# A change to a kernel

A Trainium2 kernel in raw Bass. Each change is traced through the code before it is run; then its result is given, and at the end why.

## The inputs

From the reference program:

~~~python
D_MODEL = 1024
BATCH = 1
SEQ = 2048
DEPTH = 2
DEC_BATCH = 8
DEC_SEQ = 1
PAST_LEN = 4096
PAGE_SIZE = 128
HEAD_DIM = 64
GROUP_W = D_MODEL // 4
CONV_W = GROUP_W
CONV_K = 3
RWKV_W = GROUP_W
RWKV_HEADS = RWKV_W // HEAD_DIM
LORA_W = 64
LORA_A = 64
RWKV_SHIFT_W = 3 * RWKV_W + LORA_W + LORA_A
MLA_HEADS = GROUP_W // HEAD_DIM
Q_RANK = 256
KV_RANK = 128
NOPE_DIM = 64
ROPE_DIM = 32
V_DIM = HEAD_DIM
MLA_W = MLA_HEADS * V_DIM
N_MEM = 256
MEM_HEADS = 4
MEM_W = MEM_HEADS * HEAD_DIM
D_MIX = CONV_W + RWKV_W + MLA_W + MEM_W
IN_SPLITS = (CONV_W, CONV_W, CONV_W, CONV_W, RWKV_SHIFT_W, RWKV_W, Q_RANK, KV_RANK, ROPE_DIM, MLA_W, MEM_W, MEM_W)
D_IN = 4 * CONV_W + RWKV_SHIFT_W + RWKV_W + Q_RANK + KV_RANK + ROPE_DIM + MLA_W + 2 * MEM_W
RWKV_SPLITS = (RWKV_W, RWKV_W, RWKV_W, LORA_W, LORA_A)
Q_BLOCK = 128
RMS_EPS = 1e-6
LNX_EPS = 64e-5
ROPE_BASE = 10000.0
DECAY_SCALE = 0.6065306597
MLA_SCALE = (NOPE_DIM + ROPE_DIM) ** -0.5
NEG_INF = -1e30
~~~

The reference program's inputs, by name, type and shape:

~~~text
x_prompt: float32 [1, 2048, 1024]
x_sample: float32 [8, 1, 1024]
cache_ckv: float32 [2, 320, 128, 128]
cache_krope: float32 [2, 320, 128, 32]
cache_mem_k: float32 [2, 8, 256, 4, 64]
cache_mem_v: float32 [2, 8, 256, 4, 64]
state_conv: float32 [2, 8, 2, 256]
state_rwkv_shift: float32 [2, 8, 896]
state_rwkv: float32 [2, 8, 4, 64, 64]
page_table: int32 [8, 32]
mem_prompt: float32 [1, 256, 1024]
pre_norm_g: float32 [2, 1024]
post_norm_g: float32 [2, 1024]
w_in: float32 [2, 1024, 3360]
w_out: float32 [2, 1024, 1024]
conv_w: float32 [2, 3, 256]
rwkv_mu: float32 [2, 896]
rwkv_w0: float32 [2, 256]
rwkv_w2: float32 [2, 64, 256]
rwkv_a0: float32 [2, 256]
rwkv_a2: float32 [2, 64, 256]
rwkv_k_k: float32 [2, 256]
rwkv_k_a: float32 [2, 256]
rwkv_r_k: float32 [2, 4, 64]
rwkv_lnx_g: float32 [2, 256]
rwkv_lnx_b: float32 [2, 256]
mla_q_norm_g: float32 [2, 256]
mla_w_uq: float32 [2, 256, 384]
mla_kv_norm_g: float32 [2, 128]
mla_w_uk: float32 [2, 128, 4, 64]
mla_w_uv: float32 [2, 128, 4, 64]
mem_norm_g: float32 [2, 1024]
w_mem_k: float32 [2, 1024, 256]
w_mem_v: float32 [2, 1024, 256]
~~~

## The kernel

This version passes the check below. Parts that the changes do not touch are left out, as marked.

~~~python
from contextlib import ExitStack
import concourse.bass as bass
import numpy as np
from concourse import mybir
F32 = mybir.dt.float32
BF16 = mybir.dt.bfloat16
I32 = mybir.dt.int32
ALU = mybir.AluOpType
ACT = mybir.ActivationFunctionType
AX = mybir.AxisListType.X
MULT, ADD, SUB, POW, MAX, MIN = ALU.mult, ALU.add, ALU.subtract, ALU.pow, ALU.max, ALU.min
P = 128
D = 1024
KD = D // P
L = 2
S = 2048
NS = 8
T = 256
NB = S // T
IT = NB + 1
C = 64
HD = 64
NH = 4
PAST, PAGE, NPHYS = 4096, 128, 320
NPG = PAST // PAGE
R, RD, NOPE = 128, 32, 64
NM = 256
# ... lines 28 to 47 left out
VECS = [("conv", 6), ("mu", 7), ("w0", 2), ("a0", 2), ("kk", 2), ("ka", 2), ("rk", 2),
        ("lg", 2), ("lb", 2), ("qn", 2), ("kn", 1), ("mn", 8)]
VOFF, _o = {}, 0
for _n, _c in VECS:
    VOFF[_n] = _o
    _o += _c
NVEC = _o
# ... lines 55 to 97 left out
    def __init__(self, l, block, m=None, e=None):
        self.m, self.e = m, e
        self.l, self.block, self.prompt = l, block, block is not None
        self.px = l * IT + block + 1 if self.prompt else l * IT
# ... lines 102 to 110 left out
        self.last = self.prompt and block + 1 == NB
        self.bank = 0 if self.last else 4
        self.fast = bool(block)
        self.fp = l * (NB - 1) + block - 1 if self.fast else None
class Sig:
    def __init__(self, ctx, nc, name, n, base=0):
        self.h, self.n, self.base = ctx.enter_context(nc.semaphore(name)), n, base
    def at(self, it, k):
        return it * self.n + (k + self.base)
def build_program(nc, a):
    ctx = ExitStack()
    with ctx:
# ... lines 123 to 125 left out
        def sig(name, n, base=0):
            s = Sig(ctx, nc, name, n, base)
            if base:
                begun.append(s)
            return s
# ... lines 131 to 134 left out
        hT = sb("hT", [P, KD, T + NS])
        sproj = sb("sproj", [P, NTILES, NS])
        mix = sb("mix", [P, 8, T])
        pr = sb("pr", [P, 7, T + 1])
# ... lines 139 to 145 left out
        kv = sb("kv", [P, 8192 + 4096])
        memKT = sb("memKT", [P, 2, NM])
        memV = sb("memV", [P, 2, 256])
        wuq = sb("wuq", [P, 2, NH, P])
        wukn = sb("wukn", [P, 256])
        wukT = sb("wukT", [64, NH, R])
        wuv = sb("wuv", [P, 256])
        w2a2 = sb("w2a2", [P, 256])
        vecrow = sb("vecrow", [NVEC, P])
        vec = sb("vec", [P, NVEC])
        postg = sb("postg", [P, D])
        cs = sb("cs", [NOPE + RD, 2, T])
        xin = sb("xin", [P, 2, D])
        st = sb("st", [P, 48]); xsum = sb("xsum", [P, 16])
# ... lines 160 to 175 left out
        shs = sb("shs", [P, 7, NS]); cvs = sb("cvs", [P, 2, NS, 2]); raw = sb("raw", [P, 7, NS])
# ... lines 177 to 179 left out
        smix = sb("smix", [P, 8, NS]); sck = sb("sck", [P, NS]); smq = sb("smq", [P, 2, NS])
# ... lines 181 to 185 left out
        PP = [ctx.enter_context(nc.psum_tensor(f"bank{i}", [P, 512], F32)) for i in range(8)]
# ... lines 187 to 191 left out
        xn = swaa[:, :, :].rearrange("p a t -> p (a t)")
# ... lines 193 to 216 left out
        junk = mix[:, :, :].rearrange("p k t -> p (k t)")
        Q96f = Q96[:, :, :].rearrange("p h t -> p (h t)")
        fst = Q96f[:, 0:5 * P]
        shn = Q96f[0:NS, 0:896]
        cvn = qr[0:2 * NS, 0, :]
        memx = hT[:, :, :].rearrange("p k t -> p (k t)")[:, 0:2 * D].rearrange("p (j d) -> p j d", j=2)
        xfirst = kv[:, 4096:6144].rearrange("p (j d) -> p j d", j=2)
        memT = kv[:, 8192:10240].rearrange("p (k n) -> p k n", k=KD)
# ... lines 225 to 242 left out
        woutd = [wout[:, 0, :], wout[:, 1, :]] + [winf[:, i * D:(i + 1) * D] for i in range(4)] \
# ... lines 244 to 248 left out
        def small(o, k, rows=slice(0, P)):
# ... lines 250 to 257 left out
        ssab = kv[:, 7680 + 424:7680 + 440]
        cko, krs = kv[0:NS, 5632:5760], kv[0:NS, 5760:5792]
        T1f, T2f, T3f = (t[:, :, :].rearrange("p a t -> p (a t)") for t in (T1, T2, T3))
        def K(name, n=None, m=P):
            w = dict(CONSTS)[name] if n is None else n
            return cst[0:m, COFF[name]:COFF[name] + w]
        def V(name, i=0, n=1):
            return vec[:, VOFF[name] + i:VOFF[name] + i + n]
        def mx(B):
            return mix if B.prompt else smix
        ident, bones, ones = K("ident"), K("bones"), K("ones")
# ... lines 269 to 272 left out
        s_const = sig("const_loaded", 0)
        s_lvl = sig("layer_vectors_loaded", 16 * (len(VECS) + 1))
        s_lw = sig("layer_weights_loaded", 16 * 9)
        s_mtl = sig("memory_tokens_loaded", 16)
# ... lines 277 to 285 stand in the diff
        s_fp = sig("prompt_states_turned", 1)
        s_fpr = sig("prompt_states_read", 1)
        s_x = sig("x_loaded", 64)
        s_xf = sig("first_rows", 16)
# ... lines 290 to 293 left out
        s_xn = sig("x_normalised", 2, base=1)
        s_xt = sig("x_transposed", 2)
        s_hT = sig("h_ready", 2)
# ... lines 297 to 380 left out
        s_od = sig("residual_stored", 16, base=1)
# ... lines 382 to 417 left out
        def prompt_rows(l, tok):
            rows = xres[l, tok:tok + T, :] if l else a["x_prompt"][0, tok:tok + T, :]
            return rows.rearrange("(t p) d -> p t d", p=P)
# ... lines 421 to 426 stand in the diff
                    body(Block(l, m * 2 + e, m, e), m, e)
        def sample_values(p):
            return PP[6][:, 2 * P + p * NS:2 * P + (p + 1) * NS]
# ... lines 430 to 445 left out
        @blk.sync
        def _(sp):
            for s in begun:
# ... lines 449 to 476 stand in the diff
                sp.dma_start(wm[:, :, 256:512], a["w_mem_v"][sl].rearrange("a (k p) n -> p (a k) n", p=P)).then_inc(s_mw.h, 16)
                if l:
                    sp.wait_ge(s_od.h, s_od.at((l - 1) * IT + 1, 0))
                sp.dma_start(xfirst, prompt_rows(l, 0)).then_inc(s_xf.h, 16)
            for l in range(L):
                sl = bass.ds(l, 1)
                count = [0]
                def put(dst, src):
                    sp.dma_start(dst, src).then_inc(s_lw.h, 16)
# ... lines 486 to 492 stand in the diff
                        sp.sem_inc(s_x.h, 64)
                    rows = xres[l, tok:tok + T, :] if l else a["x_prompt"][0, tok:tok + T, :]
                    for g in range(4):
# ... lines 496 to 506 stand in the diff
                    sp.dma_start(gain[32 * g:32 * g + 32, :], a["pre_norm_g"][sl, 256 * g:256 * g + 256].broadcast_to([32, 256])).then_inc(s_scs.h, 16)
                put(postg[:, :], a["post_norm_g"][sl, :].broadcast_to([P, D]))
                for t in range(2):
                    put(wuq[:, t, :, 0:96], a["mla_w_uq"][sl, t * P:(t + 1) * P, :].rearrange("a p (h n) -> (a p) h n", n=96))
                put(wukn[:, :], a["mla_w_uk"][sl].rearrange("a r h d -> (a r) (h d)"))
# ... lines 512 to 515 left out
                put(shn[:, :], a["state_rwkv_shift"][sl].rearrange("a b c -> (a b) c"))
                put(cvn[:, :], a["state_conv"][sl].rearrange("a b k c -> (a b k) c"))
                assert count[0] == s_lw.n
                def block(B):
                    rope_rows(B)
                    for g in range(2 if B.block else 0, NG):
# ... lines 522 to 529 left out
                        if g == 6 and B.turns:
                            sp.wait_ge(s_od.h, s_od.at(B.ot, 0))
# ... lines 532 to 543 left out
                def repack(i):
                    c = GROUPS[TILES[PAIRS[i]][0]][1]
                    rows = a["w_in"][l, :, c:c + P].rearrange("(p k) n -> p k n", k=KD)
                    sp.dma_start(wfast[l, i, :, 0:2 * 512].rearrange("p (k n) -> p k n", n=P), rows).then_inc(s_wst[0].h, 16)
                    rows = a["w_in"][l, :, c + P:c + 2 * P].rearrange("(p k) n -> p k n", k=KD)[:, KD // 2:KD, :]
                    sp.dma_start(wfast[l, i, :, 3 * 512:4 * 512].rearrange("p (k n) -> p k n", n=P), rows).then_inc(s_wst[1].h, 16)
                def rope_rows(B):
                    tok, n = B.tok, B.n
                    sp.wait_ge(s_kvd.h, s_kvd.at(B.it, 0))
                    for p in (0, NOPE):
                        sp.dma_start(cs[p:p + RD, :, 0:n], csd[:, :, bass.ds(tok, n)].rearrange("c p t -> p c t")).then_inc(s_cs.h, 16)
                def store_rows(ot, tok):
                    sp.wait_ge(s_of.h, s_of.at(ot, 1))
                    o = xres[l + 1:l + 2, bass.ds(tok, T), :].rearrange("a (t p) d -> p (a t) d", p=P)
                    sp.dma_start(o, xin[:, :, :]).then_inc(s_od.h, 16)
# ... lines 559 to 563 left out
                def in_weights(ip, g):
# ... lines 565 to 574 left out
                    src = a["w_in"][sl, :, c0:c0 + w].rearrange("a (p k) n -> p (a k) n", k=KD)
                    for k0, k1 in ([(0, KD)] if c0 else [(1, KD), (0, 1)]):
                        sp.dma_start(win2[g % 2][:, k0:k1, 0:w], src[:, k0:k1, :]).then_inc(s_wi[g % 2].h, 16)
# ... lines 578 to 593 left out
                def out_weights(it, ip, i):
# ... lines 595 to 606 left out
                    sp.dma_start(woutd[i] if last else woutq[i % 4], a["w_out"][sl, k * P:(k + 1) * P, :].rearrange("a p n -> (a p) n")).then_inc(s_wo[i % 4].h, 16)
                def prompt_block(B, m, e):
# ... lines 609 to 620 left out
                    if B.turns:
                        sp.wait_ge(s_xn.h, s_xn.at(B.px + 1, 2))
                    else:
                        sp.wait_ge(s_od.h, s_od.at(B.ot, 0))
# ... lines 625 to 628 left out
                    if B.block == 0:
                        sp.wait_ge(s_mem["kvr"].h, s_mem["kvr"].at(l, 1))
# ... lines 631 to 663 left out
                sp.wait_ge(s_od.h, s_od.at(B.ot, 0))
                sp.dma_start(xin[0:NS, 0, :], sample_rows(l)).then_inc(s_xl.h, 16)
            sp.wait_ge(s_od.h, L * IT * s_od.n + 1)
# ... lines 667 to 670 left out
            sp.wait_ge(s_mem["out"].h, L * s_mem["out"].n + 1)
        @blk.tensor
        def _(pe):
            def mm(out, lhsT, rhs, start=True, stop=True):
                return pe.matmul(out, lhsT, rhs, start=start, stop=stop, skip_group_check=True)
            def tr(out, in_, w):
                return pe.transpose(out, in_, ident[0:w, 0:w])
            def turn_vectors(l):
                pe.wait_ge(s_lvl.h, s_lvl.at(l, s_lvl.n))
                mm(PP[7][:, 0:NVEC], vecrow[:, :], ident[0:NVEC, 0:NVEC]).then_inc(s_vt.h, 1)
            def turn_memory(l):
                for j in range(2):
                    pe.wait_ge(s_mem["xn"].h, s_mem["xn"].at(l, j + 1))
                    for dt in range(KD):
# ... lines 685 to 696 stand in the diff
            def tile(B, t, k0=0, k1=KD):
# ... lines 698 to 703 stand in the diff
                        pe.wait_ge(s_kc.h, s_kc.at(B.ip, 1))
                    if B.fast and t in (7, 8):
                        pe.wait_ge(s_pp.h, s_pp.at(B.fp, 2))
                    elif B.fast and t in (17, 18):
# ... lines 708 to 720 left out
                if f == 64:
                    for k in range(KD):
# ... lines 723 to 837 left out
            def key_norms(B):
                pe.wait_ge(s_sq.h, s_sq.at(B.it, 1))
                mm(halves(6, B.n), bones, T2[:, :, 0:B.n]).then_inc(s_sqd.h, 1)
# ... lines 841 to 844 left out
            def bonus(B):
                pe.wait_ge(s_sq.h, s_sq.at(B.it, 3))
                mm(halves(3, B.n), bones, T2[:, :, 0:B.n]).then_inc(s_sqd.h, 1)
# ... lines 848 to 981 left out
            def attention(B, l, m, e):
# ... lines 983 to 1019 left out
                if B.turns:
                    pe.wait_ge(s_ss.h, s_ss.at(B.px + 1, 1))
                    mm(PP[4][:, 0:8], K("rep"), xsum[:, 0:8]).then_inc(s_xt.h, 2)
# ... lines 1023 to 1080 left out
            def group_norm(B, part):
                if part == 0:
# ... lines 1083 to 1086 left out
                    mm(halves(2, B.n), bones, yy[:, :, 0:B.n]).then_inc(s_lm.h, 1)
                else:
                    pe.wait_ge(s_lc.h, s_lc.at(B.it, 1))
                    mm(halves(2, B.n), bones, T2[:, :, 0:B.n]).then_inc(s_lv.h, 1)
            def project_out(B):
# ... lines 1092 to 1096 left out
                for i0, k in enumerate(OUT_ORDER):
                    if k == 6:
                        pe.wait_ge(s_mix.h, s_mix.at(B.ot, 1))
                    if B.prompt:
                        pe.wait_ge(s_wo[i0 % 4].h, s_wo[i0 % 4].at(B.ip, 16 * (i0 // 4 + 1)))
                    if B.prompt:
                        sample_step(B, i0)
                    wo = woutq[i0 % 4] if B.prompt and not B.last else woutd[i0]
                    if k == 2 and B.prompt:
                        pe.wait_ge(s_lvr.h, s_lvr.at(B.it, 1))
                    for j in range(B.tiles):
                        for i in range(2):
                            last = mm(PP[B.bank + 2 * j + i][0:w, :], mx(B)[:, k, j * P:j * P + w], wo[:, i * 512:(i + 1) * 512],
                                      i0 == 0, i0 == KD - 1)
                    last.then_inc(s_wou.h, 1)
                    if B.last and i0 < 7:
                        decode(B.unit + 1, i0 + 1)
            def project_sample(B, i0, halves):
                k = OUT_ORDER[i0]
# ... lines 1116 to 1122 stand in the diff
            def prompt_states(l):
                tr(PP[6][0:7, 0:P], halo[:, :], P)
                for p in range(2):
                    tr(PP[6][0:2, P + p * P:P + (p + 1) * P], u[:, p, 0:2], P)
                    last = tr(PP[7][0:HD, p * P:(p + 1) * P], BD[:, p, :], P)
                last.then_inc(s_fp.h, 1)
            def sample_step(B, i0):
                l = B.l
                if B.block == 0:
                    if i0 == 1:
# ... lines 1133 to 1136 left out
                    elif i0 == 3:
                        pe.wait_ge(s_sdv.h, s_sdv.at(l, SDV["normed"]))
                        for h in range(NH):
                            for t in range(2):
                                mm(PP[1][:, h * NS:(h + 1) * NS], wuq[:, t, h, :], sqd[:, t, :], t == 0, t == 1)
                        tr(PP[1][0:NS, P:2 * P], sck[:, :], P)
                        tr(PP[1][0:NS, 2 * P:2 * P + RD], skrr, RD).then_inc(s_spe.h, 1)
# ... lines 1144 to 1187 left out
            def decode(n, slot):
# ... lines 1189 to 1202 left out
                def rotary(half):
                    if half == 0:
                        if b < NS - 1:
                            pe.wait_ge(s_of.h, s_of.at(n // NS * IT + b + 1, 0))
# ... lines 1207 to 1257 left out
                elif slot == 7:
                    pe.wait_ge(s_dsr.h, s_dsr.at(n, 1))
                    for half in range(2):
                        last = tr(PP[6][:, half * P:(half + 1) * P], dS[:, half * P:(half + 1) * P], P)
                    last.then_inc(s_dst.h, 1)
                elif slot == 8:
                    pe.wait_ge(s_dm1.h, s_dm1.at(n, 1))
                    tr(PP[7][0:8, 384:512], sd[:, 0:8], P).then_inc(s_dmt.h, 1)
# ... lines 1266 to 1272 left out
                    mm(PP[7][:, 0:NH], dav4[:, :], K("sel")).then_inc(s_dvt.h, 1)
            pe.wait_ge(s_const.h, 32)
            for l in range(L):
                if l == 0:
# ... lines 1277 to 1307 stand in the diff
                    rwkv_chunks(B)
                    attention(B, l, m, e)
                    attention_out(B)
# ... lines 1311 to 1333 left out
        def _(v):
            def drain():
                v.drain()
            def scalars(ap, n):
                return ap.unsqueeze(2).broadcast_to([ap.shape[0], ap.shape[1], n])
# ... lines 1339 to 1341 left out
            def read_vectors(l):
                v.wait_ge(s_vt.h, s_vt.at(l, 1))
                v.tensor_copy(vec[:, :], PP[7][:, 0:NVEC]).then_inc(s_vr.h, 1)
                drain()
            def normalise_memory(l):
                for j in range(2):
                    v.wait_ge(s_mem["ss"].h, s_mem["ss"].at(l, j + 1))
                    last = v.tensor_scalar(st[:, 4 + j:5 + j], st[:, j:j + 1], 1.0 / D, EPS, MULT, ADD)
                    inverse_roots(s_mem["pw"], s_mem["pr"], last, l, j + 1)
                    v.tensor_scalar(memx[:, j, :], memx[:, j, :], st[:, 4 + j:5 + j], None, MULT).then_inc(s_mem["xn"].h, 1)
            def halves(bank, n, parts=P):
                return PP[bank][0:parts, :].rearrange("p (a t) -> p a t", a=2)[:, :, 0:n]
# ... lines 1354 to 1361 stand in the diff
                if k == 0:
                    v.wait_ge(s_scs.h, s_scs.at(B.l, 112))
                    v.wait_ge(s_xr.h, s_xr.at(B.px + 1, 2))
                v.scalar_tensor_tensor(xq[:, k, :], xq[:, k, :], xsum[:, 8 + k:9 + k], gain[:, :], MULT, MULT)
            def turn_rows(B, k0, k1):
                if k0 == 0:
                    v.wait_ge(s_pj.h, s_pj.at(B.ip, NTILES))
                for k in range(k0, k1):
                    last = v.transpose(hT[:, :, 32 * k:32 * k + 32], xq[:, k, :].rearrange("p (i k) -> p k i", k=KD))
                if k1 == 8:
                    last.then_inc(s_hT.h, 2)
                    drain()
                    v.tensor_copy(st[:, 47:48], st[:, 46:47]).then_inc(s_xn.h, 2)
            def token_sums(B):
                h = [[hT[:, a * 4:(a + 1) * 4, j * P:(j + 1) * P] for j in range(2)] for a in range(2)]
# ... lines 1377 to 1397 left out
            def shift(B, a0, a1, seen):
# ... lines 1399 to 1408 left out
                v.tensor_tensor(d, d, scalars(V("mu", a0, a1 - a0), n), MULT)
                drain()
                v.tensor_tensor(cur, cur, d, ADD)
                v.tensor_copy(pr[:, a0:a1, 0:1], halo[:, a0:a1].unsqueeze(2)).then_inc(s_shift.h, 1)
                drain()
            def bonus(B):
                n = B.n
                v.wait_ge(s_sqd.h, s_sqd.at(B.it, 3))
                v.tensor_tensor(bon[:, :, 0:n], halves(3, n), pr[:, 4:6, 1:1 + n], MULT).then_inc(s_bor.h, 1)
            def rwkv_prepare(B):
# ... lines 1419 to 1425 left out
                v.tensor_tensor(t1, kx, scalars(V("kk", 0, 2), n), MULT)
# ... lines 1427 to 1467 left out
                    v.tensor_scalar(T2[:, p, 0:n], aa[:, p, 0:n], -1.0, V("ka", p), ADD, MULT)
# ... lines 1469 to 1473 left out
                v.tensor_tensor(t2, t2, scalars(V("rk", 0, 2), n), MULT).then_inc(s_sq.h, 1)
# ... lines 1475 to 1491 left out
                v.scalar_tensor_tensor(ckr[:, 0:n], ckr[:, 0:n], V("kn"), sqn[:, 0, 0:n], MULT, MULT)
                for t in range(2):
                    last = v.scalar_tensor_tensor(qd[:, t, 0:n], qd[:, t, 0:n], V("qn", t), sqn[:, 1, 0:n], MULT, MULT)
# ... lines 1495 to 1498 left out
                    v.tensor_scalar(T3[:, p, 0:n], taps[p][0], V("conv", p), None, MULT)
                    drain()
                    v.scalar_tensor_tensor(T3[:, p, 0:n], taps[p][1], V("conv", 2 + p), T3[:, p, 0:n], MULT, ADD)
                    drain()
                    v.scalar_tensor_tensor(T3[:, p, 0:n], u[:, p, 2:2 + n], V("conv", 4 + p), T3[:, p, 0:n], MULT, ADD)
# ... lines 1504 to 1623 left out
            def variance(B):
                n = B.n
                v.wait_ge(s_lv.h, s_lv.at(B.it, 1))
                v.tensor_scalar(T1[:, :, 0:n], halves(2, n), 1.0 / HD, LN_EPS, MULT, ADD).then_inc(s_rw.h, 1)
# ... lines 1628 to 1634 left out
                    v.tensor_scalar(yy[:, p, 0:n], yy[:, p, 0:n], V("lg", p), V("lb", p), MULT, ADD)
# ... lines 1636 to 1639 left out
            def attention(B, l, m, e):
                n0, n = steps_before(l, m, e), 8 * (m + 1)
                def masked_max(c):
                    row, kc, _, _, _ = chunk_of(c, m)
                    w, bank = chunk_width(B, c, m), PP[score_bank(c)]
# ... lines 1645 to 1673 left out
            def gate_attention(B):
                n = B.n
                v.wait_ge(s_uv.h, s_uv.at(B.ot, 1))
                if B.prompt:
# ... lines 1678 to 1680 left out
                    v.tensor_tensor(x, x, halves(5, n), MULT).then_inc(s_uvr.h, 1)
                    return
                for p in range(2):
                    v.scalar_tensor_tensor(smix[:, 4 + p, 0:n], smix[:, 4 + p, 0:n], 0.5, sample_values(p), MULT, MULT)
            def memory_max(B, j):
                top, neg, _, _ = mst[j]
                v.wait_ge(s_ms.h, s_ms.at(B.ip, j + 1))
                for h in range(2):
                    v.tensor_reduce(top[:, 2 * h:2 * h + 2], halves(6 * j + h, T), AX, MAX)
# ... lines 1690 to 1695 left out
                drain()
                v.tensor_tensor(Pm[j], Pm[j], scalars(inv, T), MULT).then_inc(s_mn.h, 1)
            def memory_out(B):
                v.wait_ge(s_mo.h, s_mo.at(B.ip, 1))
# ... lines 1700 to 1705 stand in the diff
                    r = st[0:w, 32 + j:33 + j]
                    v.tensor_tensor(r, st[0:w, 8 + 2 * j:9 + 2 * j], st[0:w, 9 + 2 * j:10 + 2 * j], ADD)
                    drain()
                    last = v.tensor_scalar(r, r, 1.0 / D, EPS, MULT, ADD)
                    k = 2 // B.tiles
# ... lines 1711 to 1717 stand in the diff
                    last = v.tensor_tensor(xin[0:w, j, :], xin[0:w, j, :], xn[0:w, :], ADD)
                    if j == B.tiles - 1:
                        last.then_inc(s_of.h, 1)
                    drain()
            def sample_latents(B, scaled):
# ... lines 1723 to 1736 left out
                v.scalar_tensor_tensor(sck[:, :], sproj[:, 7, :], V("kn"), sinv[:, 0, :], MULT, MULT)
                for t in range(2):
                    last = v.scalar_tensor_tensor(sqd[:, t, :], sproj[:, 9 + t, :], V("qn", t), sinv[:, 1, :], MULT, MULT)
# ... lines 1740 to 1755 left out
                src = PP[1][:, 0:32].rearrange("p (h b) -> p b h", h=NH)
# ... lines 1757 to 1760 left out
            def sample_prepare(B, scaled):
# ... lines 1762 to 1768 left out
                v.tensor_tensor(sT3, sT3, scalars(V("mu", 0, 7), NS), MULT)
# ... lines 1770 to 1773 left out
                v.tensor_tensor(sT1, kx, scalars(V("kk", 0, 2), NS), MULT)
# ... lines 1775 to 1778 left out
                    v.tensor_scalar(sT3[:, p, :], cvs[:, p, :, 0], V("conv", p), None, MULT)
                    drain()
                    v.scalar_tensor_tensor(sT3[:, p, :], cvs[:, p, :, 1], V("conv", 2 + p), sT3[:, p, :], MULT, ADD)
                    drain()
                    v.scalar_tensor_tensor(sT3[:, p, :], su[:, p, :], V("conv", 4 + p), sT3[:, p, :], MULT, ADD)
# ... lines 1784 to 1804 left out
                    v.tensor_scalar(sT3[:, p, :], saa[:, p, :], -1.0, V("ka", p), ADD, MULT)
# ... lines 1806 to 1810 left out
                v.tensor_tensor(sT2, sT2, scalars(V("rk", 0, 2), NS), MULT).then_inc(s_sdv.h, 1)
# ... lines 1812 to 1826 left out
            def sample_states(B, steps, turned):
# ... lines 1828 to 1831 left out
                for i in steps:
# ... lines 1833 to 1836 left out
                    for q in range(2):
                        rows = PP[q][:, :].rearrange("p (a j) -> p a j", j=64)
# ... lines 1839 to 1875 left out
                    v.tensor_scalar(syy[:, p, :], syy[:, p, :], V("lg", p), V("lb", p), MULT, ADD)
# ... lines 1877 to 1904 left out
            def decode_shift(n):
# ... lines 1906 to 1909 left out
                v.tensor_scalar(dmx[:, 0:8], ident[0:8, 0:8], dmx[:, 8:9], None, MULT).then_inc(s_dmd.h, 1)
# ... lines 1911 to 1929 left out
            def sample_memory(l):
                v.reciprocal(msum[:, :, :, :].rearrange("p b a h -> p (b a h)"), msum[:, :, :, :].rearrange("p b a h -> p (b a h)"))
                drain()
                for h in range(2):
# ... lines 1934 to 1937 left out
                    mm_ = smix[H, 6:8, 0:NS].rearrange("p a b -> p b a")
                    last = v.scalar_tensor_tensor(mm_, mm_, 0.5, t4, MULT, MULT)
                drain()
                v.tensor_copy(st[:, 47:48], st[:, 46:47]).then_inc(s_mix.h, 1)
            v.memset(st[:, 40:48], 0.0)
# ... lines 1943 to 1948 left out
            v.wait_ge(s_const.h, 32)
            for l in range(L):
                if l == 0:
                    read_vectors(0)
                v.memset(pr[:, :, 0:1], 0.0)
                v.memset(u[:, :, 0:2], 0.0)
                v.memset(BD[:, :, :], 0.0)
                drain()
# ... lines 1957 to 1975 stand in the diff
                def block(B, m, e):
                    rwkv_prepare(B)
                    rwkv_chunks(B)
# ... lines 1979 to 2012 left out
                    if B.block < 5:
                        drain()
                        v.tensor_copy(st[:, 47:48], st[:, 46:47]).then_inc(s_sbk.h, 1)
# ... lines 2016 to 2021 left out
                v.tensor_copy(st[:, 47:48], st[:, 46:47]).then_inc(s_otr.h, 1)
# ... lines 2023 to 2027 left out
                    normalise_memory(l + 1)
                    take_memory(l + 1)
                residual(B)
# ... lines 2031 to 2036 stand in the diff
                def memory_squares(l):
                    act.wait_ge(s_mtl.h, s_mtl.at(l, 16))
                    for j in range(2):
                        act.activation(junk[:, j * D:(j + 1) * D], memx[:, j, :], ACT.Square, accum_out=st[:, j:j + 1]).then_inc(s_mem["ss"].h, 1)
# ... lines 2041 to 2043 left out
                def memory_out():
                    act.wait_ge(s_mem["kvr"].h, s_mem["kvr"].at(l, 1))
                    for j in range(2):
                        act.dma_start(a["mem_k"][sl, j * P:(j + 1) * P, :].rearrange("a m c -> (a m) c"), T1[:, j, :]).then_inc(s_mem["out"].h, 16)
                        act.dma_start(a["mem_v"][sl, j * P:(j + 1) * P, :].rearrange("a m c -> (a m) c"), memV[:, j, :]).then_inc(s_mem["out"].h, 16)
                def rows_of(px):
                    return xfirst if px == l * IT + 1 else xin
                def sum_squares(px, tiles=2, out=flat3(OO)):
                    if px == l * IT + 1:
# ... lines 2053 to 2055 left out
                    for j in range(tiles):
                        if j:
                            act.drain()
                        act.activation(out[:, 0:D], rows_of(px)[:, j, :], ACT.Square, accum_out=st[:, j:j + 1]).then_inc(s_ss.h, 2 // tiles)
                    act.drain()
                def sum_quarters(px):
                    act.wait_ge(s_x.h, s_x.at(px, 64))
                    for t in range(8):
                        if t == 4:
                            act.drain()
                        last = act.activation(flat3(OO)[:, (t % 4) * 256:(t % 4 + 1) * 256], xq[:, t, :], ACT.Square, accum_out=xsum[:, t:t + 1])
                    last.then_inc(s_ss.h, 1)
                def take_sums(px):
# ... lines 2069 to 2078 stand in the diff
                    for dt in range(KD):
                        last = act.mul(hT[:, dt, cols], PP[bank + dt // 4][:, (dt % 4) * P:(dt % 4) * P + w], preT[:, dt:dt + 1])
                    last.then_inc(s_hT.h, k)
                def tile_cols(j):
                    return slice(j * P, (j + 1) * P)
                def take_tile(B, t, o):
                    f = TILES[t][3]
                    bank = tile_bank(t)
                    act.wait_ge(s_pj.h, s_pj.at(B.ip, t + 1))
                    if f == 64:
                        if B.ns:
                            act.activation(sproj[0:f, t, :], PP[bank][f:P, P:P + NS], ACT.Copy)
                        for j in range(2):
                            J = slice(j * P, (j + 1) * P)
                            act.activation(krp[:, J], PP[bank][f * j + RD:f * j + 2 * RD, 0:P], ACT.Copy)
                            last = act.activation(o[:, J], PP[bank][f * j:f * j + RD, 0:P], ACT.Copy)
# ... lines 2095 to 2099 left out
                    act.activation(o, PP[bank][0:o.shape[0], 0:T], ACT.Copy).then_inc(s_pa.h, tiles)
# ... lines 2101 to 2105 left out
                def begin(B):
# ... lines 2107 to 2127 left out
                    def halves(bank, m, parts=P):
                        return PP[bank][0:parts, :].rearrange("p (a t) -> p a t", a=2)[:, :, 0:m]
                    def tanh():
                        act.wait_ge(s_shift.h, s_shift.at(it, 1))
                        act.activation(pr[0:64, 6, 1:1 + n], pr[0:64, 6, 1:1 + n], ACT.Tanh).then_inc(s_lor.h, 1)
# ... lines 2133 to 2160 left out
                def decode(n, t):
# ... lines 2162 to 2196 left out
                    elif t == 10:
                        act.wait_ge(s_dv.h, s_dv.at(n, 1))
                        for j in range(4):
                            last = act.activation(dav4[32 * j:32 * j + NH, :], PP[7][32 * j:32 * j + NH, 256:384], ACT.Copy)
# ... lines 2201 to 2210 stand in the diff
                        act.wait_ge(s_of.h, s_of.at(it, 1))
                        act.dma_start(xres[sn, S:S + NS, :].rearrange("a p d -> p (a d)"), xin[0:NS, 0, :]).then_inc(s_od.h, 16)
                def variance_root(B):
                    act.wait_ge(s_rw.h, s_rw.at(B.it, 2))
                    act.activation(T1[:, :, :], T1[:, :, :], ACT.Ln)
                    act.drain()
                    act.activation(T1[:, :, :], T1[:, :, :], ACT.Exp, scale=-0.5).then_inc(s_rd.h, 1)
                def block(B, m, e):
# ... lines 2219 to 2271 left out
                    for out, src in ((a["ckv"], ckvN), (a["krope"], kro[:, :, :])):
                        act.dma_start(out[sl, bass.ds(B.tok, T), :].rearrange("a (t p) c -> p (a t) c", p=P), src).then_inc(s_co.h, 16)
                    level(2)
                    act.wait_ge(s_kr.h, s_kr.at(B.it, 2))
                    act.activation(vals[:, bass.ds(B.block * 2, 2), :], PP[6][:, :].rearrange("p (a t) -> p a t", a=2), ACT.Copy).then_inc(s_krt.h, 1)
# ... lines 2277 to 2361 left out
                def sample_gates():
# ... lines 2363 to 2366 left out
                    for p in range(2):
                        c = slice(p * NS, (p + 1) * NS)
# ... lines 2369 to 2373 left out
                act.wait_ge(s_vr.h, s_vr.at(l, 1))
                act.mul(nvec[:, 0:2], V("w0", 0, 2), 0.5)
                act.mul(nvec[:, 2:4], V("a0", 0, 2), 0.5)
                act.drain()
                px = l * IT
                act.wait_ge(s_mem["tp"].h, s_mem["tp"].at(l, 2))
                act.wait_ge(s_const.h, 48)
                sum_squares(px, 1, junk)
# ... lines 2382 to 2394 stand in the diff
                if l + 1 < L:
                    memory_squares(l + 1)
                finish(Block(l, None))
        @blk.gpsimd
        def _(pool):
# ... lines 2400 to 2402 left out
            pool.wait_ge(s_const.h, 32)
# ... lines 2404 to 2417 left out
            def x_roots(px, tiles=2):
                k = 2 // tiles
                for j in range(tiles):
# ... lines 2421 to 2425 left out
                    pool.tensor_tensor(st[:, 4 + j:5 + j], st[:, 4 + j:5 + j], mhalf[:, :], POW).then_inc(s_xr.h, k)
# ... lines 2427 to 2435 left out
            for l in range(L):
# ... lines 2437 to 2449 left out
                def gather(b, q):
                    dst, cache, g = (pieces[q], "cache_ckv", 16) if q < 4 else (krg, "cache_krope", 4)
                    pool.indirect_dma_start(dst, None, a[cache].rearrange("l n (g k) r -> (l n g) (k r)", g=g),
                                            bass.IndirectOffsetOnAxis(ap=idc[:, q, b:b + 1], axis=0)).then_inc(s_dg[q].h, 16)
# ... lines 2454 to 2524 left out
~~~

## The check

Each version is built for the chip and then run in the instruction-level simulator with its race detector on. The run must end, and the outputs must be finite and agree with the reference within bounds. A version can fail by a data race, a semaphore race, a deadlock, NaN or inf, wrong values, a read of memory that it has not written, or a refusal by the build. The simulator fills memory that was never written with NaN and refuses most reads of bytes that still belong to an earlier tile. The race detector takes semaphore waits and drains, with what follows from them, as order. Queue order serves between TensorE's matmuls and transposes, except in the row-tile case below; on another engine it does not order a compute instruction's write after an earlier compute instruction's read, whatever the distance. It also counts as data races, when nothing orders them, two engines on one PSUM bank and 32-partition quadrant, reads included; two matmuls from different row tiles of one tiling mode into one bank and quadrant; and two Pool instructions in which different Q7 cores both read or both write the same 16 partitions, the cores being counted from each operand's start partition. A wait on an engine's compute instruction covers its earlier compute instructions. Most reads of SBUF or PSUM bytes last written under another tensor's name are refused, padding included.

## Change 1, to the kernel above

~~~diff
--- before.py
+++ after.py
@@ -277,9 +277,9 @@
         s_mw = sig("memory_weights_loaded", 32)
         s_vt = sig("vectors_transposed", 1)
         s_vr = sig("vectors_ready", 1, base=1)
-        s_wr = sig("small_weights_read", 1)
+        s_wr = sig("small_weights_read", 4)
         s_wt = sig("small_weights_transposed", 1)
-        s_mem = {n: sig("mem_" + n, c, int(n == "out")) for n, c in dict(ss=2, xn=2, tp=2, hT=1, kv=2, kvr=1, kt=1, out=64, pw=2, pr=2).items()}
+        s_mem = {n: sig("mem_" + n, c, int(n == "out")) for n, c in dict(ss=2, xn=2, tp=2, hT=4, kv=2, kvr=1, kt=1, out=64, pw=2, pr=2).items()}
         s_state = sig("states_stored", 16 * (2 + NH), base=1)
         s_sts = sig("decode_states_stored", 16 * (NS + 4))
         s_o0 = sig("first_rows_scaled", 1)
@@ -421,6 +421,24 @@
         def sample_rows(l):
             return xres[l, S:S + NS, :] if l else a["x_sample"][:, 0, :]
         blk = ctx.enter_context(nc.Block())
+        def vector_rows(eng, l):
+            sl = bass.ds(l, 1)
+            def rows(name, src):
+                n = dict(VECS)[name]
+                eng.dma_start(vecrow[VOFF[name]:VOFF[name] + n, :], src.rearrange("a (n p) -> (a n) p", p=P)).then_inc(s_lvl.h, 16)
+            eng.dma_start(preT[:, :], a["pre_norm_g"][sl, :].rearrange("a (p k) -> p (a k)", k=KD)).then_inc(s_lvl.h, 16)
+            rows("conv", a["conv_w"][sl].rearrange("a k c -> a (k c)"))
+            rows("mu", a["rwkv_mu"][sl, :])
+            rows("w0", a["rwkv_w0"][sl, :])
+            rows("a0", a["rwkv_a0"][sl, :])
+            rows("kk", a["rwkv_k_k"][sl, :])
+            rows("ka", a["rwkv_k_a"][sl, :])
+            rows("rk", a["rwkv_r_k"][sl].rearrange("a h d -> a (h d)"))
+            rows("lg", a["rwkv_lnx_g"][sl, :])
+            rows("lb", a["rwkv_lnx_b"][sl, :])
+            rows("qn", a["mla_q_norm_g"][sl, :])
+            rows("kn", a["mla_kv_norm_g"][sl, :])
+            rows("mn", a["mem_norm_g"][sl, :])
         def prompt_loop(eng, body, l):
             for m in range(NB // 2):
                 for e in range(2):
@@ -449,28 +467,13 @@
                 sp.sem_inc(s.h, 1)
             sp.dma_start(cst[:, :], a["cst"]).then_inc(s_const.h, 16)
             sp.dma_start(fmask[:, :], a["fm"]).then_inc(s_const.h, 16)
-            sp.wait_ge(s_const.h, 32)
             def memory_loads(l):
                 sl = bass.ds(l, 1)
                 sp.wait_ge(s_pj.h, s_pj.at(l * NB, 0))
                 sp.dma_start(memx, a["mem_prompt"][0].rearrange("(t p) d -> p t d", p=P)).then_inc(s_mtl.h, 16)
-                def rows(name, src):
-                    n = dict(VECS)[name]
-                    sp.dma_start(vecrow[VOFF[name]:VOFF[name] + n, :], src.rearrange("a (n p) -> (a n) p", p=P)).then_inc(s_lvl.h, 16)
-                sp.wait_ge(s_vr.h, s_vr.at(l, 0))
-                sp.dma_start(preT[:, :], a["pre_norm_g"][sl, :].rearrange("a (p k) -> p (a k)", k=KD)).then_inc(s_lvl.h, 16)
-                rows("conv", a["conv_w"][sl].rearrange("a k c -> a (k c)"))
-                rows("mu", a["rwkv_mu"][sl, :])
-                rows("w0", a["rwkv_w0"][sl, :])
-                rows("a0", a["rwkv_a0"][sl, :])
-                rows("kk", a["rwkv_k_k"][sl, :])
-                rows("ka", a["rwkv_k_a"][sl, :])
-                rows("rk", a["rwkv_r_k"][sl].rearrange("a h d -> a (h d)"))
-                rows("lg", a["rwkv_lnx_g"][sl, :])
-                rows("lb", a["rwkv_lnx_b"][sl, :])
-                rows("qn", a["mla_q_norm_g"][sl, :])
-                rows("kn", a["mla_kv_norm_g"][sl, :])
-                rows("mn", a["mem_norm_g"][sl, :])
+                if l:
+                    sp.wait_ge(s_vr.h, s_vr.at(l, 0))
+                    vector_rows(sp, l)
                 wm = kv[:, 0:4096].rearrange("p (k n) -> p k n", k=KD)
                 sp.wait_ge(s_av.h, s_av.at(l, 0))
                 sp.dma_start(wm[:, :, 0:256], a["w_mem_k"][sl].rearrange("a (k p) n -> p (a k) n", p=P)).then_inc(s_mw.h, 16)
@@ -486,7 +489,6 @@
                     count[0] += 16
                 if l == 0:
                     memory_loads(0)
-                sp.wait_ge(s_od.h, s_od.at(l * IT, 0))
                 def load_x(px, tok):
                     sp.wait_ge(s_xn.h, s_xn.at(px, 0))
                     if px == l * IT + 2:
@@ -496,11 +498,13 @@
                         sp.dma_start(xq[32 * g:32 * g + 32, :, :], rows[:, 256 * g:256 * g + 256].rearrange("(t j) c -> j t c", j=32)).then_inc(s_x.h, 16)
                 sp.wait_ge(s_xn.h, s_xn.at(l * IT, 0))
                 if l == 0:
+                    sp.wait_ge(s_const.h, 32)
                     sp.dma_start(xin[NS:P, 0, :], a["x_prompt"][0, 0:P - NS, :]).then_inc(s_const.h, 16)
                     sp.dma_start(xin[0:NS, 0, :], sample_rows(l)).then_inc(s_x.h, 16)
                     sp.sem_inc(s_x.h, 48)
                 else:
                     sp.sem_inc(s_x.h, 64)
+                sp.wait_ge(s_od.h, s_od.at(l * IT, 0))
                 for p in (0, RD, NOPE):
                     sp.dma_start(scs[p:p + RD, :, :], csd[:, :, S:S + NS].rearrange("c p t -> p c t")).then_inc(s_scs.h, 16)
                 for g in range(4):
@@ -685,12 +689,10 @@
                         c = (dt % 2) * T + j * P
                         last = tr(PP[dt // 2][:, c:c + P], memx[:, j, dt * P:(dt + 1) * P], P)
                     last.then_inc(s_mem["tp"].h, 1)
-            def turn_x(px, j, k=1, bank=6):
-                if j and bank == 6:
-                    pe.wait_ge(s_hT.h, s_hT.at(px, j))
+            def turn_x(px, rows, j, k=1, bank=6):
                 pe.wait_ge(s_xn.h, s_xn.at(px, j + k))
                 for dt in range(KD):
-                    last = tr(PP[bank + dt // 4][:, (dt % 4) * P:(dt % 4 + 1) * P], xn.rearrange("p (c k) -> p k c", k=KD)[:, dt, :], P)
+                    last = tr(PP[bank + dt // 4][:, (dt % 4) * P:(dt % 4 + 1) * P], rows.rearrange("p (c k) -> p k c", k=KD)[:, dt, :], P)
                 last.then_inc(s_xt.h, k)
             def halves(bank, n, parts=P):
                 return PP[bank][0:parts, :].rearrange("p (a t) -> p a t", a=2)[:, :, 0:n]
@@ -698,6 +700,8 @@
                 g, i, c, f = TILES[t]
                 bank = tile_bank(t)
                 if k0 == 0:
+                    if not B.block and t < 4:
+                        pe.wait_ge(s_wr.h, s_wr.at(B.l, t + 1))
                     if i == 0:
                         pe.wait_ge(s_wi[g % 2].h, s_wi[g % 2].at(B.ip, loads_of_slot(g)))
                     if f == 64:
@@ -1116,7 +1120,7 @@
                 if k < 4:
                     pe.wait_ge(s_srr.h, s_srr.at(B.l, 1))
                 for i in halves:
-                    last = mm(PP[B.bank + i][0:B.n, :], smix[:, k, :], woutd[i0][:, i * 512:(i + 1) * 512],
+                    last = mm(PP[B.bank + i][32 * i:32 * i + B.n, :], smix[:, k, :], woutd[i0][:, i * 512:(i + 1) * 512],
                               i0 == 0, i0 == 5)
                 if halves[-1] == 1:
                     last.then_inc(s_wou.h, 1)
@@ -1277,31 +1281,32 @@
                     turn_vectors(0)
                     turn_memory(0)
                 pe.wait_ge(s_mw.h, s_mw.at(l, s_mw.n))
-                pe.wait_ge(s_mem["hT"].h, s_mem["hT"].at(l, 1))
                 wm = kv[:, 0:4096].rearrange("p (k n) -> p k n", k=KD)
                 for j in range(2):
                     for k in range(KD):
+                        if j == 0 and k % 2 == 0:
+                            pe.wait_ge(s_mem["hT"].h, s_mem["hT"].at(l, k // 2 + 1))
+                        if j == 1 and k == KD // 2:
+                            turn_x(l * IT, xn, 0, 2)
                         last = mm(PP[2 + j][:, :], memT[:, k, j * P:(j + 1) * P], wm[:, k, :], k == 0, k == KD - 1)
                     last.then_inc(s_mem["kv"].h, 1)
-                    if j == 0:
-                        turn_x(l * IT, 0, 2)
-                turn_x(l * IT + 1, 0, bank=4)
-                pe.wait_ge(s_mem["kvr"].h, s_mem["kvr"].at(l, 1))
-                for p in range(2):
-                    for j in range(2):
-                        last = tr(PP[1][:, p * T + j * P:p * T + (j + 1) * P], T1[:, j, p * P:(p + 1) * P], P)
-                last.then_inc(s_mem["kt"].h, 1)
+                turn_x(l * IT + 1, xfirst[:, 0, :], 0, bank=4)
+                pe.wait_ge(s_hT.h, s_hT.at(l * IT, 2))
+                turn_x(l * IT + 1, xfirst[:, 1, :], 1)
                 pe.wait_ge(s_lw.h, s_lw.at(l, s_lw.n))
                 mm(PP[0][:, 0:NS], shn[:, 0:P], ident[0:NS, 0:NS])
                 for i in range(1, 7):
                     tr(PP[0][:, i * NS:(i + 1) * NS], shn[:, i * P:(i + 1) * P], NS)
                 for p in range(2):
                     tr(PP[0][:, 64 + 16 * p:80 + 16 * p], cvn[:, p * P:(p + 1) * P], 16)
+                pe.wait_ge(s_mem["kvr"].h, s_mem["kvr"].at(l, 1))
+                for p in range(2):
+                    for j in range(2):
+                        last = tr(PP[1][:, p * T + j * P:p * T + (j + 1) * P], T1[:, j, p * P:(p + 1) * P], P)
+                last.then_inc(s_mem["kt"].h, 1)
                 for h in range(NH):
                     last = tr(PP[2][0:64, h * P:(h + 1) * P], wukn[:, h * 64:(h + 1) * 64], P)
                 last.then_inc(s_wt.h, 1)
-                pe.wait_ge(s_wr.h, s_wr.at(l, 1))
-                turn_x(l * IT + 1, 1)
                 def block(B, m, e):
                     pe.wait_ge(s_hT.h, s_hT.at(B.px, 2))
                     project(B)
@@ -1354,8 +1359,7 @@
             def take_memory(l):
                 v.wait_ge(s_mem["tp"].h, s_mem["tp"].at(l, 2))
                 for i in range(4):
-                    last = v.tensor_tensor(memT[:, 2 * i:2 * i + 2, :], halves(i, T), scalars(V("mn", 2 * i, 2), T), MULT)
-                last.then_inc(s_mem["hT"].h, 1)
+                    v.tensor_tensor(memT[:, 2 * i:2 * i + 2, :], halves(i, T), scalars(V("mn", 2 * i, 2), T), MULT).then_inc(s_mem["hT"].h, 1)
             def seen_tiles(B, k):
                 v.wait_ge(s_pa.h, s_pa.at(B.ip, k))
             def scale_rows(B, k):
@@ -1700,6 +1704,7 @@
                 v.scalar_tensor_tensor(mix[:, 6:8, :], mix[:, 6:8, :], 0.5, halves(2, T), MULT, MULT).then_inc(s_mix.h, 1)
             def residual(B):
                 w, it = min(B.n, P), B.ot
+                r0 = 0 if B.prompt else 32
                 v.wait_ge(s_xl.h, s_xl.at(it, 16))
                 v.wait_ge(s_os.h, s_os.at(it, 1))
                 for j in range(B.tiles):
@@ -1711,7 +1716,7 @@
                     inverse_roots(s_pw, s_pr, last, it, (j + 1) * k, k)
                     for i in range(2):
                         q = slice(i * 512, (i + 1) * 512)
-                        last = v.scalar_tensor_tensor(xn[0:w, q], PP[B.bank + 2 * j + i][0:w, :], r, postg[0:w, q], MULT, MULT)
+                        last = v.scalar_tensor_tensor(xn[0:w, q], PP[B.bank + 2 * j + i][r0 * i:r0 * i + w, :], r, postg[0:w, q], MULT, MULT)
                     if j == 0 and B.prompt:
                         last.then_inc(s_o0.h, 1)
                     drain()
@@ -1957,19 +1962,19 @@
                 if l == 0:
                     normalise_memory(0)
                     take_memory(0)
-                v.wait_ge(s_mem["kv"].h, s_mem["kv"].at(l, 2))
                 for j in range(2):
+                    v.wait_ge(s_mem["kv"].h, s_mem["kv"].at(l, j + 1))
                     v.tensor_copy(T1[:, j, :], PP[2 + j][:, 0:256])
                     last = v.tensor_copy(memV[:, j, :], PP[2 + j][:, 256:512])
                 last.then_inc(s_mem["kvr"].h, 1)
                 v.wait_ge(s_mem["kt"].h, s_mem["kt"].at(l, 1))
-                v.tensor_copy(memKT[:, :, :], PP[1][:, :].rearrange("p (a m) -> p a m", a=2))
-                v.wait_ge(s_wt.h, s_wt.at(l, 1))
-                v.tensor_copy(wuq[:, :, :, 96:112], wuq[:, :, :, 80:96])
-                v.tensor_copy(wuq[:, :, :, 112:128], wuq[:, :, :, 64:80])
-                v.tensor_copy(wukT[:, :, :], PP[2][0:64, :].rearrange("p (h r) -> p h r", h=NH))
                 v.tensor_copy(shs[:, :, :], PP[0][:, 0:56].rearrange("p (a b) -> p a b", a=7))
                 v.tensor_copy(cvs[:, :, :, :], PP[0][:, 64:96].rearrange("p (a b k) -> p a b k", a=2, b=NS)).then_inc(s_wr.h, 1)
+                v.tensor_copy(memKT[:, :, :], PP[1][:, :].rearrange("p (a m) -> p a m", a=2)).then_inc(s_wr.h, 1)
+                v.wait_ge(s_wt.h, s_wt.at(l, 1))
+                v.tensor_copy(wukT[:, :, :], PP[2][0:64, :].rearrange("p (h r) -> p h r", h=NH)).then_inc(s_wr.h, 1)
+                v.tensor_copy(wuq[:, :, :, 96:112], wuq[:, :, :, 80:96])
+                v.tensor_copy(wuq[:, :, :, 112:128], wuq[:, :, :, 64:80]).then_inc(s_wr.h, 1)
                 v.wait_ge(s_mem["out"].h, s_mem["out"].at(l, 64))
                 v.tensor_copy(st[:, 47:48], st[:, 46:47])
                 drain()
@@ -2031,6 +2036,7 @@
         @blk.scalar
         def _(act):
             ctx.enter_context(nc.allow_non_contiguous_dma(reason="rows of small states"))
+            vector_rows(act, 0)
             act.wait_ge(s_const.h, 32)
             for l in range(L):
                 sl, sn = bass.ds(l, 1), bass.ds(l + 1, 1)
@@ -2069,10 +2075,9 @@
                     act.wait_ge(s_xt.h, s_xt.at(px, 2))
                     act.activation(xsum[:, 8:16], PP[4][:, 0:8], ACT.Copy).then_inc(s_ss.h, 1)
                 def normalise(px, j, k=1):
-                    if j:
-                        act.wait_ge(s_xt.h, s_xt.at(px, j))
                     act.wait_ge(s_xr.h, s_xr.at(px, j + k))
-                    act.mul(xn[:, :], rows_of(px)[:, j, :], st[:, 4 + j:5 + j]).then_inc(s_xn.h, k)
+                    rows = rows_of(px)[:, j, :]
+                    act.mul(xn[:, :] if px == l * IT else rows, rows, st[:, 4 + j:5 + j]).then_inc(s_xn.h, k)
                 def take_h(px, j, cols, k=1, bank=6):
                     act.wait_ge(s_xt.h, s_xt.at(px, j + k))
                     w = cols.stop - cols.start
@@ -2201,10 +2206,11 @@
                         last.then_inc(s_dvc.h, 1)
                 def finish(B):
                     it, w = B.ot, min(B.n, P)
+                    r0 = 0 if B.prompt else 32
                     act.wait_ge(s_wou.h, s_wou.at(it, KD))
                     for j in range(B.tiles):
                         for i in range(2):
-                            last = act.activation(junk[0:w, (2 * j + i) * 512:(2 * j + i + 1) * 512], PP[B.bank + 2 * j + i][0:w, :], ACT.Square,
+                            last = act.activation(junk[0:w, (2 * j + i) * 512:(2 * j + i + 1) * 512], PP[B.bank + 2 * j + i][r0 * i:r0 * i + w, :], ACT.Square,
                                                   accum_out=st[0:w, 8 + 2 * j + i:9 + 2 * j + i])
                     last.then_inc(s_os.h, 1)
                     if not B.prompt:
@@ -2382,13 +2388,12 @@
                 normalise(px, 0, 2)
                 act.wait_ge(s_xn.h, s_xn.at(px, 2))
                 sum_squares(px + 1, 2, junk)
-                act.wait_ge(s_xt.h, s_xt.at(px, 2))
                 normalise(px + 1, 0)
+                normalise(px + 1, 1)
                 take_h(px, 0, slice(T, T + NS), 2)
                 take_h(px + 1, 0, tile_cols(0), bank=4)
-                normalise(px + 1, 1)
+                take_h(px + 1, 1, tile_cols(1))
                 memory_out()
-                take_h(px + 1, 1, tile_cols(1))
                 prompt_loop(lambda: act, block, l)
                 for t in (9, 10):
                     decode(l * NS + NS - 1, t)
~~~

### Trace

1. Hunks in order.
- `s_wr` goes from 1 to 4 counts per layer, `s_mem["hT"]` from 1 to 4.
- `vector_rows(eng, l)` is factored out. It touches `preT`, `vecrow` and `s_lvl`.
- SP drops its early `s_const` wait and loads vectors only for `l` above 0. The `s_const` 32 wait moves before the `xin[NS:P]` load, and the `s_od` wait moves after the `xin` loads.
- `turn_x` takes `rows` and loses its `s_hT` wait.
- `tile` waits on `s_wr` for t < 4 in blocks without `B.block`.
- `project_sample` writes half i at partitions 32*i. `residual` and `finish` read there.
- PE memory matmuls (banks 2 and 3) wait on `s_mem["hT"]` piecewise. The sample turn moves into j = 1. The prompt turns read `xfirst`. The kt transposes move later, after the `shn` and `cvn` ones.
- `take_memory` increments after each of its four ops.
- DVE reads banks 2 and 3 one by one. The copies from banks 0, 1 and 2 are reordered, with four `s_wr` increments.
- ACT issues `vector_rows(act, 0)`. `normalise` works in place for prompt rows. The last `take_h` call moves ahead of `memory_out`, and `normalise(px + 1, 1)` ahead of the `take_h` calls.

2. Vector loads. `VECS` has 12 entries, and `vector_rows` issues 1 + 12 = 13 DMAs of 16, which is 208. `s_lvl` is `16 * (len(VECS) + 1)` = 208. For layer 0 ACT issues them into memory with no earlier user on the printed lines. For layer 1 SP keeps `s_vr.at(1, 0)`. The count agrees.

3. `s_const`. Is the 48 wait on ACT still meaningful? The third load follows `sp.wait_ge(s_const.h, 32)`, so waits for 32 cannot be met by a mix with it. Settled by that moved line.

4. `s_wr`. DVE increments after `cvs`, `memKT`, `wukT` and the second `wuq` copy, making 4 per layer. PE waits 1 to 4 for t = 0..3. `tile_bank` is in left-out lines. By t = 3 all four copies are done, but which bank each of the first tiles takes cannot be seen.

5. Sample halves. For a sample block `self.last` is false, so the bank is 4. Half 0 writes `PP[4][0:8]` and half 1 writes `PP[5][32:40]`. `residual` uses r0 = 32 with tiles = 1, so it reads `PP[4][0:8]` and `PP[5][32:40]`, and `finish` reads the same. The output start partition 32 is a legal column tile. K stays 128, so both matmuls use all rows. In the DVE op only `postg` is an SBUF tensor input and `r` is a pointer scalar, both at partition 0, so no pair of SBUF inputs lies in different quadrants. Writers and readers agree.

6. In-place normalising. `sum_squares(px + 1, 2, junk)` reads `xfirst` and ends with `act.drain()`, so the later write by `normalise(px + 1, 0)` is ordered after those reads. The scale `st[:, 4]` for px + 1 is rewritten by Pool only after `s_ss` of px + 1, and that follows ACT's wait `s_xn.at(px, 2)`. PE reads `xfirst[:, j, :]` after `s_xn.at(px + 1, j + 1)`. Later writers of kv 4096 to 6144 are in left-out lines.

7. The turn order. ACT: normalise px, squares, normalise both prompt tiles, take px, take tile 0, take tile 1. PE: turn px inside j = 1 (banks 6 and 7), tile 0 (banks 4 and 5), then `s_hT.at(px, 2)`, then tile 1 (banks 6 and 7). `take_h(px, ...)` needs only `s_xt` 2 from the first turn, so there is no cycle. Bank 6 is free before its reuse because `s_hT` counts that read. Bank 7 also held the vectors for layer 0. `read_vectors(0)` reads it before `take_memory(0)` on DVE, and PE has passed hT 4 at k = 6 of j = 0, so this reuse is ordered.

8. Banks 0, 1 and 2 after memory. PE writes the `shn` results to bank 0 after hT 4. DVE's wait on kt covers those earlier PE instructions. The kt transposes write bank 1 after `kvr`. The `wukn` transposes write bank 2 also after `kvr`, so DVE has read `PP[2]` by then. All ordered.

9. Memory matmuls against `take_memory`. `turn_memory` puts dt in `PP[dt // 2]`, so banks 0 to 3 hold dt pairs 0/1, 2/3, 4/5 and 6/7. DVE runs i = 0..3: `memT[:, 2 * i:2 * i + 2, :]` from `halves(i, T)`, which is `PP[i]`, one increment each.
 PE at j = 0:
 - k = 0 waits hT 1. Its operand `memT[:, 0, 0:128]` is written. Its output is `PP[2 + j][:, :]` = bank 2, all 512 columns, start true.
 - k = 2 waits hT 2, k = 4 waits 3, k = 6 waits 4.

10. Is bank 2 free when k = 0 writes it? hT 1 means only that DVE has finished i = 0, reading bank 0. Its read of bank 2 is i = 2, which gives hT 3. The k = 0 to 3 matmuls run after hT 1 or 2, hence with nothing ordering them after that read.

11. Does another wait cover it? The wait before the loop is `s_mw` at 32, raised by SP's weight DMAs. SP issues them after `s_pj`, `s_vr` (layer 1) and `s_av` waits, none of which follows `take_memory` of this layer. At layer 0 PE goes straight from `turn_memory(0)` to `s_mw` and then to hT 1. The removed `wait_ge(s_mem["hT"].h, ...at(l, 1))` stood after all four reads under the old count, and was the line that protected bank 2. For j = 1 bank 3 is safe, since hT 4 was awaited at k = 6.

12. Consequence. DVE's read of `PP[2]` and PE's write of `PP[2]` share bank and all quadrants, unordered. The Trainium skill's PSUM page says a TensorE write beside another engine's access on one bank and quadrant raises `PSUM_COLLISION`, so this is both a conflict and an overwrite of transposed tokens dt 4 and 5. If the overwrite happened in time, `memT[:, 4:6]` would be wrong as well, but the race is met first.

13. Weighing. The other places close on printed lines or rest on unseen bank maps. The bank 2 write under hT 1 is unordered on every schedule of layer 0, near the start of the run. A data race between PE and DVE on `PP[2]` is to be expected.

Verdict before the run: it fails with a data race (chance of passing: 4 in 100).

### Result

The version failed with a data race.

~~~text
PsumBankConflict: PSUM bank conflict (core 0): PE WRITE(bank2) and the earlier DVE READ(bank2) both use PSUM bank 2, partitions 0-31, and nothing orders them: the earlier instruction is DVE instruction #17 and engine PE is only synchronized with DVE instructions through #15.
Prior Instruction I-22891 : DVE TensorTensor out=[dt.float32@kv_set+9216:[[12288, 128], [1, 512]]] in=[dt.float32@bank2_set:[[512, 128], [1, 512]], dt.float32@vec_set+34:[[38, 128], [1, 2], [0, 256]]] op=AluOpType.mult  update:S[mem_hT]++1
Current Instruction I-1467 :  PE Matmult wait:S[mem_hT]>=1 out=[dt.float32@bank2_set:[[512, 128], [1, 512]]] in=[dt.float32@kv_set:[[12288, 128], [1, 512]], dt.float32@kv_set+8192:[[12288, 128], [1, 128]]] start_tensor_calc=True stop_tensor_calc=False tile_size=(128, 128) tile_position=(0, 0) 
~~~

## Trying a fix

Steps 10 to 12 already found this fault. The Matmult waiting on `mem_hT` at 1 is the k = 0 write of bank2; DVE #17 is the i = 2 TensorTensor, writing kv+9216 from bank2, while PE knows DVE only through #15, i = 0. The first count has to cover the bank 2 read.

~~~diff
--- before.py
+++ after.py
@@ -1289,5 +1289,6 @@
                         if j == 1 and k == KD // 2:
                             turn_x(l * IT, xn, 0, 2)
-                        last = mm(PP[2 + j][:, :], memT[:, k, j * P:(j + 1) * P], wm[:, k, :], k == 0, k == KD - 1)
+                        dt = (k + KD // 2) % KD
+                        last = mm(PP[2 + j][:, :], memT[:, dt, j * P:(j + 1) * P], wm[:, dt, :], k == 0, k == KD - 1)
                     last.then_inc(s_mem["kv"].h, 1)
                 turn_x(l * IT + 1, xfirst[:, 0, :], 0, bank=4)
@@ -1359,5 +1360,5 @@
             def take_memory(l):
                 v.wait_ge(s_mem["tp"].h, s_mem["tp"].at(l, 2))
-                for i in range(4):
+                for i in (2, 3, 0, 1):
                     v.tensor_tensor(memT[:, 2 * i:2 * i + 2, :], halves(i, T), scalars(V("mn", 2 * i, 2), T), MULT).then_inc(s_mem["hT"].h, 1)
             def seen_tiles(B, k):
~~~

With banks taken in the order 2, 3, 0, 1, count 1 follows the bank 2 read and supplies slices 4 and 5, which the first two matmuls now use; counts 2 to 4 supply 6/7, 0/1 and 2/3. Bank 3 is written after count 4. Counts and start flags stay, and only the summation order changes. The main risk is a hidden second fault, such as a later writer of `xfirst` in left-out lines or an unseen `tile_bank` mapping. Chance of passing: 76 in 100.

The patched version passed the check.

The pass confirms that no conflict remains on bank 2, and that the in-place `normalise`, the split sample halves and the four `s_wr` counts pass together in the simulator; the patched version was not run on a chip. The patch cures the fault: the first count now follows the bank 2 read. It gives up nothing of the change and adds no wait. No hunk was tested alone.

## Why change 1 failed

The deciding rule, in the message and the Trainium skill's PSUM page, is that two engines on one bank and quadrant need an order. Before the change, one increment after all four trips, with PE's wait ahead of the loop, protected the first matmul. By that page an overlap on a chip raises `PSUM_COLLISION` and can corrupt reads.

The trace in hindsight. The trace's forecast was right. Step 10 decided it, and step 11 closed the other possible waits; the message confirms both.

Recounted and correct: 13 vector loads give 208, four `hT` counts per layer, and bank 2 read at trip i = 2 in the failing version.

Step 4 left the first tiles' banks open because `tile_bank` is not printed. Step 6 relied partly on Pool lines left out and left later writers of `kv` 4096 to 6144 open. The failing run stopped before settling these. The patched version keeps the staged `s_wr` counts, the in-place `normalise` and the split sample halves, and it passes the check with all of them.

To carry over. When one completion count is split so that a consumer can start earlier, check the consumer's output bank as well as its input: every access by another engine to a bank and quadrant that the consumer writes must be ordered before that write, by the partial count it waits for or by another wait.
